# A change to a kernel

A Trainium2 kernel in raw Bass. Each change is traced through the code before it is run; then its result is given, and at the end why.

## The inputs

From the reference program:

~~~python
D_MODEL = 1024
BATCH = 1
SEQ = 2048
DEPTH = 1
DEC_BATCH = 8
DEC_SEQ = 4
PAST_LEN = 2048
PAGE_SIZE = 128
CHUNK = 128
A_GROUPS = 4
A_WIDTH = D_MODEL // 2
A_GROUP_DIM = A_WIDTH // A_GROUPS
HEAD_DIM = 64
B_HEADS = (D_MODEL // 2) // HEAD_DIM
B_KV_HEADS = 2
B_GROUP = B_HEADS // B_KV_HEADS
WINDOW = 128
ROPE_THETA = 10000.0
N_BRANCH = 2
N_GROUPS = 4
EXPERTS_PER_GROUP = 8
N_EXPERTS = N_GROUPS * EXPERTS_PER_GROUP
TOP_K = 2
EXPERT_HIDDEN = D_MODEL // 4
MOE_BLOCK = 128
EPS = 1e-6
Q_WIDTH = B_HEADS * HEAD_DIM
KV_WIDTH = B_KV_HEADS * HEAD_DIM
PROJ_SPLITS = [A_WIDTH, 2 * A_WIDTH, 2 * A_WIDTH + Q_WIDTH, 2 * A_WIDTH + Q_WIDTH + KV_WIDTH, 2 * A_WIDTH + Q_WIDTH + 2 * KV_WIDTH]
PROJ_COLS = 2 * A_WIDTH + Q_WIDTH + 2 * KV_WIDTH + N_BRANCH * D_MODEL
kernel_name = "gated_parallel_chunkmlp_swa_hmoe_step"
_drawn_inputs = setup_inputs
def setup_inputs(seed: int = 0) -> dict:
    key = jax.random.key(seed)
    ks = jax.random.split(key, 32)
    f32 = jnp.float32
    def nrm(k, shape, scale=1.0):
        return jax.random.normal(k, shape, f32) * scale
    L = DEPTH
    D = D_MODEL
    cw = min(WINDOW, PAST_LEN)
    return {
        'x_prompt': nrm(ks[0], (BATCH, SEQ, D)),
        'x_sample': nrm(ks[1], (DEC_BATCH, DEC_SEQ, D)),
        'cache_k': nrm(ks[2], (L, DEC_BATCH, cw, B_KV_HEADS, HEAD_DIM)),
        'cache_v': nrm(ks[3], (L, DEC_BATCH, cw, B_KV_HEADS, HEAD_DIM)),
        'c_prompt': nrm(ks[4], (BATCH, D)),
        'c_sample': nrm(ks[5], (DEC_BATCH, D)),
        'w_ada': nrm(ks[6], (L, D, 6 * D), 0.5 * D ** -0.5),
        'b_ada': nrm(ks[7], (L, 6 * D), 0.02),
        'norm1_g': 1.0 + nrm(ks[8], (L, D), 0.02),
        'w_in': nrm(ks[9], (L, D, PROJ_COLS), D ** -0.5),
        'ln_v_g': 1.0 + nrm(ks[10], (L, A_WIDTH), 0.02),
        'ln_v_b': nrm(ks[11], (L, A_WIDTH), 0.02),
        'w_s': nrm(ks[12], (L, A_GROUPS, CHUNK, CHUNK), CHUNK ** -0.5),
        'b_s': 1.0 + nrm(ks[13], (L, A_GROUPS, CHUNK), 0.02),
        'attn_sinks': nrm(ks[14], (L, B_HEADS), 0.5),
        'w_pa': nrm(ks[15], (L, A_WIDTH, D), A_WIDTH ** -0.5),
        'w_pb': nrm(ks[16], (L, Q_WIDTH, D), Q_WIDTH ** -0.5),
        'w_o': nrm(ks[17], (L, D, D), D ** -0.5),
        'norm2_g': 1.0 + nrm(ks[18], (L, D), 0.02),
        'w_rg': nrm(ks[19], (L, D, N_GROUPS), D ** -0.5),
        'b_rg': nrm(ks[20], (L, N_GROUPS), 0.01),
        'w_re': nrm(ks[21], (L, D, N_EXPERTS), D ** -0.5),
        'b_re': nrm(ks[22], (L, N_EXPERTS), 0.01),
        'w_gate': nrm(ks[23], (L, N_EXPERTS, D, EXPERT_HIDDEN), D ** -0.5),
        'w_up': nrm(ks[24], (L, N_EXPERTS, D, EXPERT_HIDDEN), D ** -0.5),
        'w_down': nrm(ks[25], (L, N_EXPERTS, EXPERT_HIDDEN, D), EXPERT_HIDDEN ** -0.5),
        'normf_g': 1.0 + nrm(ks[26], (D,), 0.02),
    }
def setup_inputs(seed=0):
    import zlib
    import numpy as np
    out = dict(_drawn_inputs(seed))
    spreads = {}
    factors = {'cache_k': 2.884,
     'norm1_g': 2.69,
     'ln_v_g': 2.686,
     'ln_v_b': 2.755,
     'b_s': 8.0,
     'attn_sinks': 63.882,
     'norm2_g': 5.338,
     'b_rg': 8.0,
     'b_re': 8.0,
     'normf_g': 7.669}
    for name, (base, spread) in spreads.items():
        noise = np.random.default_rng([zlib.crc32(name.encode()), seed]).standard_normal(out[name].shape)
        drawn = base * np.exp(spread * noise) if base else spread * noise
        out[name] = __import__('jax').numpy.asarray(drawn.astype(out[name].dtype))
    for name, factor in factors.items():
        out[name] = (out[name] * factor).astype(out[name].dtype)
    return out
~~~

## The kernel

This version passes the check below. Parts that the changes do not touch are left out, as marked.

~~~python
from contextlib import ExitStack
import numpy as np
import concourse.bass as bass
from concourse import mybir
F32 = mybir.dt.float32
F32R = mybir.dt.float32r
I32 = mybir.dt.int32
U32 = mybir.dt.uint32
ALU = mybir.AluOpType
ACT = mybir.ActivationFunctionType
AX_X = mybir.AxisListType.X
P = 128
D = 1024
KD = D // P
SEQ = 2048
PAST = 2048
DEC_B, DEC_T = 8, 4
MS = DEC_B * DEC_T
NT = SEQ // P
# ... lines 20 to 22 left out
HD = 64
NH = 8
NKV = 2
NC = NH // NKV
# ... lines 27 to 30 left out
HALF = HD // 2
EPS = 1e-6
MIX_COLS = 2 * AW + NH * HD + 2 * NKV * HD
# ... lines 34 to 39 left out
RING = 4
# ... lines 41 to 50 left out
def constants():
    inv = np.power(10000.0, -2.0 * np.arange(HALF) / HD).astype(np.float32)
# ... lines 53 to 75 left out
def program(nc, a, outs):
    stack = ExitStack()
    with stack:
        def dram(name, shape, dt=F32):
            return nc.dram_tensor(name, shape, dt).ap()
        s = {
# ... lines 82 to 84 left out
            "ma": dram("gated_a", (TOKENS, D)),
            "pb": dram("out_b_projected", (TOKENS, D)),
            "x1": dram("x_after_mixers", (TOKENS, D)),
            "h2": dram("h2_rows", (TOKENS, D)),
# ... lines 89 to 93 left out
        kept = {
            "counts": stack.enter_context(nc.sbuf_tensor("expert_counts", [P, NE], F32)),
            "ident": stack.enter_context(nc.sbuf_tensor("identity", [P, P], F32)),
            "c_t": stack.enter_context(nc.sbuf_tensor("silu_c_T", [P, KD, 1 + DEC_B], F32)),
        }
        with ExitStack() as weights_a:
            wa = [weights_a.enter_context(nc.sbuf_tensor(f"w_mix_{x}", [P, KD, MIX_COLS], F32R)) for x in ("hi", "lo")]
# ... lines 101 to 104 left out
        with nc.sbuf_tensor("expert_ring", [P, RING * (GU + DOWN)], F32) as ring:
# ... lines 106 to 108 left out
def tools(nc, ctx):
    def sb(name, shape, dt=F32):
        return ctx.enter_context(nc.sbuf_tensor(name, shape, dt))
# ... lines 112 to 116 left out
    def sem(name):
        used.append(nc.alloc_semaphore(name))
        return used[-1]
# ... lines 120 to 125 left out
def condition(nc, a, s, kept, wa):
# ... lines 127 to 129 left out
    BUFS = 4
    with ExitStack() as ctx:
        sb, sem = tools(nc, ctx)
# ... lines 133 to 140 left out
        raw = sb("w_mix_raw", [P, 2, MIX_COLS])
        c_in, ident_in, b_in, raw_in0, raw_in1 = [sem(n) for n in ("c_in", "ident_in", "b_ada_in", "raw_in0", "raw_in1")]
        w_in, raw_in = [sem(f"w_ada_in{n}") for n in range(BUFS)], (raw_in0, raw_in1)
# ... lines 144 to 164 left out
        def _(pool):
            for k in range(KD):
                if k >= 2:
                    pool.wait_ge(lo_ready, k - 1)
                pool.dma_start(raw[:, k % 2, :], a["w_in"][0, k * P:(k + 1) * P, 0:MIX_COLS]).then_inc(raw_in[k % 2], 16)
        @block.scalar
        def _(act):
            act.wait_ge(c_in, 32)
            nc.scalar.activation(c_tanh[:, :], c_rows[:, :], ACT.Tanh, scale=0.5).then_inc(tanhed, 1)
            for k in range(KD):
                act.wait_ge(raw_in[k % 2], 16 * (k // 2 + 1))
                nc.scalar.copy(wa[0][:, k, :], raw[:, k % 2, :]).then_inc(hi_ready, 1)
        @block.vector
        def _(dve):
# ... lines 179 to 185 left out
            for n in range(NCH):
                dve.wait_ge(hi_ready, n + 1)
                nc.vector.tensor_tensor(wa[1][:, n, :], raw[:, n % 2, :], wa[0][:, n, :].bitcast(F32),
                                        ALU.subtract).then_inc(lo_ready, 1)
# ... lines 190 to 213 left out
def three(pe, out, left, right, first=True, last=True):
# ... lines 215 to 218 left out
def sweep_mixers(nc, a, s, kept, wa, outs):
    k_prompt, v_prompt, k_sample, v_sample, chunk_v = outs[2:]
    with ExitStack() as ctx:
        sb, sem = tools(nc, ctx)
        ps = banks(nc, ctx, "mix")
        x = sb("x_rows", [P, D])
        hT = [sb(f"hT_{n}", [P, KD, P], F32R) for n in ("hi", "lo")]
# ... lines 226 to 232 left out
        qr = sb("q_rotated", [P, NC, NKV, HD])
        kr = sb("k_rotated", [P, NKV * HD])
        qT = sb("qT", [P, NC, P])
        kT = sb("kT_prev_cur", [P, 2, P])
        vv = sb("v_prev_cur_next", [P, 3, NKV * HD])
# ... lines 238 to 243 left out
        rope = sb("rope_rows", [P, 2 * HD])
# ... lines 245 to 293 left out
        def _(sp):
# ... lines 295 to 364 left out
            for t, src in ((ck, "cache_k"), (cv, "cache_v")):
                sp.dma_start(t, a[src][0].rearrange("b r g d -> r b (g d)")).then_inc(cache_in, 16)
# ... lines 367 to 428 left out
        def _(act):
# ... lines 430 to 432 left out
            def high(i, m, first=False):
# ... lines 434 to 437 left out
                for n in range(2):
                    last = nc.scalar.copy(hT[0][:, 4 * n:4 * n + 4, 0:m],
                                          ps[n][:, :].rearrange("p (k m) -> p k m", m=P)[:, :, 0:m])
                last.then_inc(hi_ready, 1)
            def keep_k(i):
                act.wait_ge(scored, i + 1)
                nc.scalar.copy(kT[:, 0, :], kT[:, 1, :]).then_inc(k_moved, 1)
            def keep_v(i, first):
                if not first:
                    act.wait_ge(pv_done, i)
                nc.scalar.copy(vv[:, 0, :], vv[:, 1, :]).then_inc(v_moved, 1)
                act.wait_ge(v_moved, i * 2 + 1)
                nc.scalar.copy(vv[:, 1, :], vv[:, 2, :]).then_inc(v_moved, 1)
            def back_probs(i):
                act.wait_ge(p_turned, i + 1)
                for n in (6, 7):
                    last = nc.scalar.copy(pT[:, 4 * n - 16:4 * n - 12, :], ps[n][:, :].rearrange("p (k m) -> p k m", m=P))
                last.then_inc(pT_a, 1)
            def back_out(i):
# ... lines 457 to 459 left out
                nc.scalar.copy(obT[:, 0, :], ps[4][:, :]).then_inc(obT_hi, 1)
            def values(i, m, first):
# ... lines 462 to 464 left out
                nc.scalar.copy(vv[0:m, 2, :], ps[2][0:m, 128:256]).then_inc(vb_ready, 1)
# ... lines 466 to 468 left out
            def turned(i, m, first):
                act.wait_ge(qk_turned, i + 1)
                nc.scalar.copy(qT[:, :, 0:m], ps[0][:, :].rearrange("p (k m) -> p k m", m=P)[:, :, 0:m]).then_inc(qT_ready, 1)
                if not first:
                    act.wait_ge(k_moved, i)
                nc.scalar.copy(kT[:, 1, 0:m], ps[1][:, 0:m]).then_inc(kT_ready, 1)
# ... lines 475 to 479 left out
            def out_a(i, m, first):
# ... lines 481 to 483 left out
                view = lambda t: t.rearrange("p (k m) -> p k m", m=P)[:, :, 0:m]
                nc.scalar.copy(view(oaT[:, 0, :]), view(ps[2][:, :])).then_inc(oaT_hi, 1)
            def softmax(i):
                for h in range(NH):
                    act.wait_ge(maxed, i * 2 + 1 + h // 4)
                    last = nc.scalar.activation(sc[:, h, :], sc[:, h, :], ACT.Exp, scale=HD ** -0.5,
                                                bias=tiny[:, 16 + h:17 + h], accum_out=tiny[:, 32 + h:33 + h])
                last = nc.scalar.activation(tiny[:, 40:48], tiny[:, 24:32], ACT.Exp).then_inc(probs, 1)
            def tile(i, first=False, m_next=P):
                values(i, P, first)
                gelu_v(i, P)
                if not first:
                    back_probs(i - 1)
                turned(i, P, first)
                if first:
                    act.wait_ge(ws_turned, 1)
                    nc.scalar.copy(wsT[:, :, :], ps[6][:, :].rearrange("p (g i) -> p g i", i=P)).then_inc(wsT_ready, 1)
                    nc.scalar.copy(wsT_s[:, :, :], ps[7][0:MS, 0:4 * MS].rearrange("p (g i) -> p g i", i=MS)).then_inc(wsT_ready, 1)
                else:
                    back_out(i - 1)
                keep_v(i, first)
                gelu_u(i, P, first)
                high(i + 1, m_next)
                out_a(i, P, first)
                softmax(i)
                keep_k(i)
# ... lines 510 to 529 left out
            for j in range(2):
                nc.scalar.activation(s_rows[:, j, :], s_rows[:, j, :], ACT.Exp, scale=HD ** -0.5,
# ... lines 532 to 535 left out
            nc.scalar.copy(obT[:, 0, :].rearrange("p (k m) -> p k m", m=P)[:, :, 0:MS], obT_f).then_inc(obT_hi, 1)
        @block.vector
        def _(dve):
# ... lines 539 to 544 left out
            def low(i, m):
                dve.wait_ge(hi_ready, i + 1)
                for n in range(2):
                    last = nc.vector.tensor_tensor(hT[1][:, 4 * n:4 * n + 4, 0:m],
                                                   ps[n][:, :].rearrange("p (k m) -> p k m", m=P)[:, :, 0:m],
                                                   hT[0][:, 4 * n:4 * n + 4, 0:m].bitcast(F32), ALU.subtract)
                last.then_inc(lo_ready, 1)
            def rotary(i, m, src, heads, done):
                w = heads * HD
                r3 = lambda t: t[0:m, 0:w].rearrange("p (h d) -> p h d", d=HD)
                co = rope[0:m, 0:HD].unsqueeze(1).to_broadcast([m, heads, HD])
                si = rope[0:m, HD:HD + HALF].unsqueeze(1).to_broadcast([m, heads, HALF])
                so = rope[0:m, HD + HALF:2 * HD].unsqueeze(1).to_broadcast([m, heads, HALF])
                nc.vector.tensor_tensor(r3(t1), r3(src), co, ALU.mult)
                nc.vector.tensor_tensor(r3(t2)[:, :, 0:HALF], r3(src)[:, :, HALF:HD], si, ALU.mult)
                nc.vector.tensor_tensor(r3(t2)[:, :, HALF:HD], r3(src)[:, :, 0:HALF], so, ALU.mult).then_inc(done, 1)
                dve.wait_ge(done, i + 1)
# ... lines 562 to 575 left out
            def norm_v(i, m, c, between=None):
# ... lines 577 to 582 left out
                nc.vector.tensor_scalar(v[0:m, :], v[0:m, :], stats[0:m, 6:7], tiny[0:m, 4:5], ALU.subtract, ALU.mult).then_inc(d_front, 1)
# ... lines 584 to 598 left out
            def low_a(i, m):
                dve.wait_ge(oaT_hi, i + 1)
                view = lambda t: t.rearrange("p (k m) -> p k m", m=P)[:, :, 0:m]
                nc.vector.tensor_tensor(view(oaT[:, 1, :]), view(ps[2][:, :]), view(oaT[:, 0, :]).bitcast(F32),
                                        ALU.subtract).then_inc(oaT_lo, 1)
            def softmax(i, mask_i, half):
# ... lines 605 to 617 left out
                nc.vector.scalar_tensor_tensor(out=at(8), in0=at(8), scalar=HD ** -0.5, in1=sink[:, heads],
# ... lines 619 to 621 left out
                nc.vector.tensor_tensor(at(24), sink[:, heads], at(8), ALU.subtract).then_inc(maxed, 1)
# ... lines 623 to 639 left out
            def low_b(i):
                dve.wait_ge(obT_hi, i + 1)
                nc.vector.tensor_tensor(obT[:, 1, :], ps[4][:, :], obT[:, 0, :].bitcast(F32), ALU.subtract).then_inc(obT_lo, 1)
            def tile(i, mask_i, first=False, m_next=P, g_next=mod):
                c = queries(i, P)
                if not first:
                    sums(i - 1)
                keys(i, P, c)
                norm_v(i, P, c, None if first else lambda: back_probs(i - 1))
                norm(i + 1, m_next, g_next)
                if not first:
                    low_b(i - 1)
                out_a(i, P, bs)
                low(i + 1, m_next)
                softmax(i, mask_i, 0)
                low_a(i, P)
                softmax(i, mask_i, 1)
# ... lines 657 to 689 left out
            nc.vector.scalar_tensor_tensor(out=tiny[:, 8:10], in0=tiny[:, 8:10], scalar=HD ** -0.5, in1=sink_s[:, :],
# ... lines 691 to 705 left out
            for g in range(NKV):
                src = ps[6][0:HD, g * P:(g + 1) * P].rearrange("p (b c t) -> p c b t", b=DEC_B, c=NC)
                last = nc.vector.tensor_copy(obT_f[g * HD:(g + 1) * HD, :, :].rearrange("p c (b t) -> p c b t", t=DEC_T), src)
            last.then_inc(smp_out, 1)
            dve.wait_ge(obT_hi, S + 1)
            view = lambda t: t.rearrange("p (k m) -> p k m", m=P)[:, :, 0:MS]
            nc.vector.tensor_tensor(view(obT[:, 1, :]), obT_f, view(obT[:, 0, :]).bitcast(F32), ALU.subtract).then_inc(obT_lo, 1)
        @block.tensor
        def _(pe):
            ident = kept["ident"]
            def turn(out, src, m=P):
                return nc.tensor.transpose(out, src, ident[0:m, 0:m])
# ... lines 718 to 730 left out
            def tile(i, m, first=False):
# ... lines 732 to 762 left out
                if not first:
# ... lines 764 to 766 left out
                    for j in range(2):
                        for g in range(NKV):
                            heads = pT[:, 2 * NC * g:2 * NC * (g + 1), :].rearrange("p (h j) q -> p h j q", j=2)[:, :, j, :]
                            last = nc.tensor.matmul(ps[4][g * HD:(g + 1) * HD, :].rearrange("p (h q) -> p h q", h=NC),
                                                    vv[:, j, g * HD:(g + 1) * HD], heads, start=(j == 0), stop=(j == 1))
# ... lines 772 to 780 left out
            def scores(i, first):
# ... lines 782 to 785 left out
                for h in (0, 4, 1, 5, 2, 6, 3, 7):
                    g, c = h // NC, h % NC
                    last = nc.tensor.matmul(ps[4 + h // 2][:, (h % 2) * 2 * P:(h % 2 + 1) * 2 * P],
                                            qT[g * HD:(g + 1) * HD, c, :],
                                            kT[g * HD:(g + 1) * HD, :, :].rearrange("p j k -> p (j k)"), start=True, stop=True)
# ... lines 791 to 822 left out
            for b in range(DEC_B):
                for g in range(NKV):
                    at = slice(g * P + b * 16, g * P + (b + 1) * 16)
                    rows = slice(g * HD, (g + 1) * HD)
# ... lines 827 to 844 left out
            for b in range(DEC_B):
                for g in range(NKV):
                    at = slice(g * P + b * 16, g * P + (b + 1) * 16)
                    cols = slice(g * HD, (g + 1) * HD)
                    nc.tensor.matmul(ps[6][0:HD, at], cv[:, b, cols], pT_s[:, at], start=True, stop=False)
                    last = nc.tensor.matmul(ps[6][0:HD, at], v_new[:, b, cols], pT2_s[:, at], start=False, stop=True)
            last.then_inc(smp_scored, 1)
def view(t, m, n):
    return t.rearrange("p (k m) -> p k m", m=P)[:, 0:n, 0:m]
def sweep_gate_a(nc, a, s, kept):
    with ExitStack() as ctx:
# ... lines 856 to 862 stand in the diff
        ma = sb("ma_rows", [P, 2, D])
        pb = sb("pb_rows", [P, 2, D])
        R = 1 + DEC_B
        PARTS = (GATE1, SHIFT2, SCALE2, GATE2)
        wc = [sb(f"w_ada_part{n}", [P, 4, 512]) for n in range(2)]
# ... lines 868 to 875 stand in the diff
        stored_ma, stored_pb = (sem("ga_st_ma0"), sem("ga_st_ma1")), (sem("ga_st_pb0"), sem("ga_st_pb1"))
        wc_in, c_ready, ada_done = (sem("ga_wc_in0"), sem("ga_wc_in1")), sem("ga_c_now"), sem("ga_ada")
        bias_in, ada_rows, ada_scaled, ada_stored = sem("ga_bias_in"), sem("ga_ada_rows"), sem("ga_ada_scaled"), sem("ga_ada_stored")
        passed = sem("ga_waits_passed")
        block = ctx.enter_context(nc.Block())
        def slices():
            for k in range(KD):
                yield a["w_in"][0, k * P:(k + 1) * P, GATE_A:GATE_A + D]
            for k in range(4):
                yield a["w_pa"][0, k * P:(k + 1) * P, :]
        @block.sync
        def _(sp):
            def load_h(i, par, m):
                src = s["hT"][bass.ds(i, 1), :, :].rearrange("o p c -> p (o c)")
                sp.dma_start(view(hb[:, par, :], m, 16).bitcast(F32), view(src, m, 16)).then_inc(tile_in[par], 16)
            def load_o(i, par, m):
                for n in range(2):
                    src = s["oT"][bass.ds(i, 1), n, :, :].rearrange("o p c -> p (o c)")
                    sp.dma_start(view(ob[:, par, n, :], m, 8).bitcast(F32), view(src, m, 8)).then_inc(tile_in[par], 16)
            def load(i, par, m, before):
                sp.wait_ge(pb_done, before)
                load_h(i, par, m)
                load_o(i, par, m)
            def load_ada(k, half, done=None):
                if done is not None:
# ... lines 901 to 922 stand in the diff
            scale2 = slice(32 * PARTS.index(SCALE2), 32 * PARTS.index(SCALE2) + R)
            sp.dma_start(gain[scale2, :], a["norm2_g"][0:1, :].to_broadcast([R, D])).then_inc(bias_in, 16)
            with sp.Fori(1, NT // 2) as p:
                for par in range(2):
                    load(p * 2 + par, par, P, p * 2 + par - 1)
                    load_ada(p, par, p * 2 + par - 1)
# ... lines 929 to 935 left out
        def _(pool):
            def store(i, par, m):
                pool.wait_ge(ma_ready, i + 1)
                pool.dma_start(s["ma"][bass.ds(i * P, m), :], ma[0:m, par, :]).then_inc(stored_ma[par], 16)
# ... lines 940 to 943 left out
                    store(p * 2 + par, par, P)
            store(NT, 0, MS)
            for par in range(2):
                pool.wait_ge(stored_ma[par], 16 * (NT // 2 + 1 - par))
                pool.wait_ge(stored_pb[par], 16 * (NT // 2 + 1 - par))
# ... lines 949 to 956 stand in the diff
                    act.wait_ge(ma_ready, i)
                for n in range(2):
                    last = nc.scalar.activation(tg[0:m, n * 512:(n + 1) * 512], ps[n][0:m, :], ACT.Tanh, scale=0.5)
                last.then_inc(tanhed, 1)
                act.wait_ge(pb_done, i + 1)
                if second is not None:
                    act.wait_ge(stored_pb[par], second)
                for n in range(2):
                    last = nc.scalar.copy(pb[0:m, par, n * 512:(n + 1) * 512], ps[4 + n][0:m, :])
                last.then_inc(pb_ready, 1)
            tile(0, 0, P, True, None)
            tile(1, 1, P, False, None)
            with act.Fori(1, NT // 2) as p:
                for par in range(2):
                    tile(p * 2 + par, par, P, False, p * 16)
            tile(NT, 0, MS, False, 16 * NT // 2)
        @block.vector
# ... lines 974 to 981 stand in the diff
                nc.vector.tensor_copy(c_now[half][:, :], kept["c_t"][:, bass.ds(k, 1), :].rearrange("p o r -> p (o r)")).then_inc(c_ready, 1)
            def tile(i, par, m, second):
                dve.wait_ge(tanhed, i + 1)
                dve.wait_ge(pa_done, i + 1)
                if second is not None:
                    dve.wait_ge(stored_ma[par], second)
                for n in range(2):
                    at = slice(n * 512, (n + 1) * 512)
                    last = nc.vector.scalar_tensor_tensor(out=ma[0:m, par, at], in0=tg[0:m, at], scalar=1.0, in1=ps[2 + n][0:m, :],
                                                          op0=ALU.add, op1=ALU.mult)
                last.then_inc(ma_ready, 1)
# ... lines 993 to 1013 left out
        def _(pe):
            def product(bank, lhs, k0, nk, m, first):
                for k in range(nk):
                    if first:
                        pe.wait_ge(raw_lo, k0 + k + 1)
                    for n in range(2):
                        last = three(nc.tensor, ps[bank + n][0:m, :], (lhs(0, k), lhs(1, k)),
                                     (w[0][:, k0 + k, n * 512:(n + 1) * 512], w[1][:, k0 + k, n * 512:(n + 1) * 512]),
                                     k == 0, k == nk - 1)
                return last
            def tile(i, par, m, landed, first):
                pe.wait_ge(tile_in[par], landed if not first else 16)
                if not first:
                    pe.wait_ge(tanhed, i)
                product(0, lambda h, k: hb[:, par, (h * KD + k) * P:(h * KD + k) * P + m], 0, KD, m, first).then_inc(gated, 1)
                if first:
                    pe.wait_ge(tile_in[par], landed)
                else:
                    pe.wait_ge(ma_ready, i)
                product(2, lambda h, k: ob[:, par, 0, (h * 4 + k) * P:(h * 4 + k) * P + m], KD, 4, m, first).then_inc(pa_done, 1)
                if not first:
                    pe.wait_ge(pb_ready, i)
                product(4, lambda h, k: ob[:, par, 1, (h * 4 + k) * P:(h * 4 + k) * P + m], KD + 4, 4, m, first).then_inc(pb_done, 1)
            def condition(i, half, landed, first=False, last=False):
                pe.wait_ge(wc_in[half], landed)
                pe.wait_ge(c_ready, i + 1)
                for j in range(4):
                    done = nc.tensor.matmul(ps[6 + half][32 * j:32 * j + R, :], c_now[half][:, :], wc[half][:, j, :],
                                            start=first, stop=last, tile_position=(0, 32 * j))
                done.then_inc(ada_done, 1)
            tile(0, 0, P, 48, True)
            condition(0, 0, 16, first=True)
            tile(1, 1, P, 48, False)
            condition(1, 1, 16, first=True)
            with pe.Fori(1, NT // 2 - 1) as p:
                for par in range(2):
                    tile(p * 2 + par, par, P, p * 48 + 48, False)
                    condition(p * 2 + par, par, p * 16 + 16)
            for par in range(2):
                tile(NT - 2 + par, par, P, 48 * (NT // 2), False)
                condition(NT - 2 + par, par, 16 * (NT // 2), last=True)
            tile(NT, 0, MS, 48 * (NT // 2 + 1), False)
def sweep_gate_b(nc, a, s, kept):
    with ExitStack() as ctx:
# ... lines 1058 to 1064 stand in the diff
        pb = sb("pb_b", [P, D])
        mb = sb("merged", [P, D])
        mT = [sb(f"merged_T_{n}", [P, D], F32R) for n in ("hi", "lo")]
# ... lines 1068 to 1074 stand in the diff
        wr = sb("w_router", [P, KD, N_GROUPS + NE])
        rb = sb("b_router", [P, N_GROUPS + NE])
        small = sb("small_b", [P, 128])
        before = sb("before", [P, P])
        ones = sb("ones", [P, P])
        half = sb("half_b", [P, 1])
        FILL = 3 * TABLE // (2 * P)
        assert 3 * TABLE % (2 * P) == 0 and FILL % 3 == 0 and FILL <= D
        empty = h2T[:, 0:FILL].bitcast(I32)
        tb = sb("rms_b", [P, 8])
        r = sb("route", [P, 256])
        idx8 = sb("route_idx", [P, 8], U32)
# ... lines 1087 to 1093 stand in the diff
        m_turned, mT_hi, mT_lo = sem("gb_m_turned"), sem("gb_mT_hi"), sem("gb_mT_lo")
        o_done, x1_step, x1_ready, x1_sumsq, root = sem("gb_o"), sem("gb_x1_step"), sem("gb_x1"), sem("gb_sumsq"), sem("gb_root")
        mean, gate1_halved, gate_weighted = sem("gb_mean"), sem("gb_ready_consts"), sem("gb_gated_b")
        h2_step, h2_ready, h2_turned, h2T_ready = sem("gb_h2_step"), sem("gb_h2"), sem("gb_h2_turned"), sem("gb_h2T")
        logits, r_step, g_diff, g_exp, v_diff, v_exp = [sem(f"gb_{n}") for n in ("logits", "r_step", "g_diff", "g_exp", "v_diff", "v_exp")]
        chosen, ranked, slot_ready = sem("gb_chosen"), sem("gb_ranked"), sem("gb_slots")
        k_step, counted = sem("gb_rank_step"), sem("gb_counted")
        stored_x1, stored_h2, scattered, filled = sem("gb_st_x1"), sem("gb_st_h2"), sem("gb_scattered"), sem("gb_filled")
        passed = sem("gb_waits_passed")
        block = ctx.enter_context(nc.Block())
# ... lines 1104 to 1113 stand in the diff
                src = s["hT"][bass.ds(i, 1), :, :].rearrange("o p c -> p (o c)")
                sp.dma_start(view(hb[:, :], m, 16).bitcast(F32), view(src, m, 16)).then_inc(h_in, 16)
            def load_m(i, m, first=False):
                if not first:
                    sp.wait_ge(merged, i)
                sp.dma_start(ma[0:m, :], s["ma"][bass.ds(i * P, m), :]).then_inc(m_in, 16)
                sp.dma_start(pb[0:m, :], s["pb"][bass.ds(i * P, m), :]).then_inc(m_in, 16)
            def load_x(i, m, first=False):
                if not first:
                    wait_apart(sp, h2_ready, i, passed)
                    sp.wait_ge(stored_x1, i * 16)
                src = a["x_prompt"][0, bass.ds(i * P, P), :] if m == P else a["x_sample"].rearrange("b t d -> (b t) d")
                sp.dma_start(x[0:m, :], src).then_inc(x_in, 16)
            def stores(i, m):
                sp.wait_ge(x1_ready, i + 1)
# ... lines 1129 to 1137 stand in the diff
                cols = slice(part * D, (part + 1) * D)
                sp.dma_start(mods[:, n, :], s["ada"][0:1, cols].to_broadcast([P, D])).then_inc(const_in, 16)
                sp.dma_start(mods_s[:, n, :], s["ada"][1:1 + DEC_B, cols].unsqueeze(1).to_broadcast([DEC_B, DEC_T, D])).then_inc(const_in, 16)
            sp.dma_start(wr[:, :, 0:N_GROUPS], a["w_rg"][0].rearrange("(k p) c -> p k c", p=P)).then_inc(const_in, 16)
            sp.dma_start(wr[:, :, N_GROUPS:], a["w_re"][0].rearrange("(k p) c -> p k c", p=P)).then_inc(const_in, 16)
            sp.dma_start(rb[:, 0:N_GROUPS], a["b_rg"][0:1, :].to_broadcast([P, N_GROUPS])).then_inc(const_in, 16)
# ... lines 1144 to 1152 stand in the diff
                load_m(i + 2, P)
                stores(i, P)
                load_x(i + 1, P)
            load_h(NT, MS)
            load_m(NT, MS)
            stores(NT - 2, P)
# ... lines 1159 to 1189 left out
                rms(i, P)
                scatter(i - 1, P)
            rms(NT, MS)
            scatter(NT - 1, P)
            scatter(NT, MS)
            pool.wait_ge(scattered, 32 * (NT + 1))
# ... lines 1196 to 1203 stand in the diff
                    act.wait_ge(merged, i)
                for n in range(2):
                    last = nc.scalar.activation(tg[0:m, n * 512:(n + 1) * 512], ps[n][0:m, :], ACT.Tanh, scale=0.5)
                last.then_inc(tanhed, 1)
            def split(i, m, first=False):
                act.wait_ge(m_turned, i + 1)
                if not first:
                    act.wait_ge(o_done, i)
                for n in range(2):
                    last = nc.scalar.copy(view(mT[0][:, n * 512:(n + 1) * 512], m, 4), view(ps[2 + n][:, :], m, 4))
                last.then_inc(mT_hi, 1)
            def square(i, m):
# ... lines 1216 to 1219 left out
                nc.scalar.activation(h2[0:m, :], x[0:m, :], ACT.Square, accum_out=tb[0:m, 0:1]).then_inc(x1_sumsq, 1)
            def h2_out(i, m):
# ... lines 1222 to 1224 left out
                for n in range(2):
                    last = nc.scalar.copy(view(h2T[:, n * 512:(n + 1) * 512], m, 4), view(ps[4 + n][:, :], m, 4))
# ... lines 1227 to 1247 left out
                frame(i)
            frame(NT - 2, m2=MS)
            frame(NT - 1, m1=MS, m2=0)
            frame(NT, m=MS, m1=0, m2=0)
            route(NT, MS)
        @block.vector
# ... lines 1254 to 1261 stand in the diff
                nc.vector.tensor_scalar(mods[:, 0, :], mods[:, 0, :], 0.5, None, ALU.mult).then_inc(gate1_halved, 1)
                nc.vector.tensor_scalar(mods_s[:, 0, :], mods_s[:, 0, :], 0.5, None, ALU.mult).then_inc(gate1_halved, 1)
                nc.vector.tensor_copy(idf[:, :], small[:, 40:41]).then_inc(gate1_halved, 1)
                dve.wait_ge(gate1_halved, 3)
            def gate(i, m, first=False):
                dve.wait_ge(tanhed, i + 1)
# ... lines 1268 to 1273 left out
                nc.vector.tensor_tensor(mb[0:m, :], tg[0:m, :], ma[0:m, :], ALU.add).then_inc(merged, 1)
            def split(i, m):
                dve.wait_ge(mT_hi, i + 1)
                for n in range(2):
                    at = slice(n * 512, (n + 1) * 512)
                    last = nc.vector.tensor_tensor(view(mT[1][:, at], m, 4), view(ps[2 + n][:, :], m, 4), view(mT[0][:, at], m, 4).bitcast(F32), ALU.subtract)
                last.then_inc(mT_lo, 1)
            def residual(i, m, g):
                dve.wait_ge(o_done, i + 1)
                dve.wait_ge(x_in, i * 16 + 16)
                for n in range(2):
                    at = slice(n * 512, (n + 1) * 512)
                    last = nc.vector.tensor_tensor(xo[0:m, at], ps[6 + n][0:m, :], g[0:m, 0, at], ALU.mult)
                last.then_inc(x1_step, 1)
                dve.wait_ge(x1_step, i + 1)
                nc.vector.tensor_tensor(x[0:m, :], x[0:m, :], xo[0:m, :], ALU.add).then_inc(x1_ready, 1)
            def norm(i, m, g):
                dve.wait_ge(root, i + 1)
                nc.vector.scalar_tensor_tensor(out=h2[0:m, :], in0=x[0:m, :], scalar=tb[0:m, 2:3], in1=g[0:m, 1, :],
                                               op0=ALU.mult, op1=ALU.mult).then_inc(h2_step, 1)
                dve.wait_ge(h2_step, i + 1)
                nc.vector.tensor_tensor(h2[0:m, :], h2[0:m, :], g[0:m, 2, :], ALU.add).then_inc(h2_ready, 1)
            def route(i, m):
# ... lines 1297 to 1308 left out
                nc.vector.tensor_scalar(r[0:m, 40:44], lg, gm, None, ALU.subtract).then_inc(g_diff, 1)
# ... lines 1310 to 1318 left out
                nc.vector.tensor_tensor(r[0:m, 49:50], r[0:m, 105:106], r[0:m, 104:105], ALU.subtract).then_inc(v_diff, 1)
# ... lines 1320 to 1383 left out
        def _(pe):
            ident = kept["ident"]
            def product(bank, lhs, k0, m, first=False):
                for k in range(KD):
                    if first:
                        pe.wait_ge(raw_lo, k0 + k + 1)
# ... lines 1390 to 1394 left out
            def gate(i, m, first=False):
# ... lines 1396 to 1398 left out
                product(0, lambda h, k: hb[:, (h * KD + k) * P:(h * KD + k) * P + m], 0, m, first).then_inc(gated, 1)
            def turn(i, m, src, bank, done):
                for k in range(KD):
                    last = nc.tensor.transpose(ps[bank + k // 4][:, (k % 4) * P:(k % 4) * P + m], src[0:m, k * P:(k + 1) * P], ident[0:m, 0:m])
                last.then_inc(done, 1)
            def turn_m(i, m):
# ... lines 1405 to 1407 left out
                turn(i, m, mb, 2, m_turned)
# ... lines 1409 to 1414 left out
            def turn_h2(i, m):
# ... lines 1416 to 1418 left out
                turn(i, m, h2, 4, h2_turned)
# ... lines 1420 to 1456 left out
GU = KD * 2 * EH
DOWN = 2 * D
def load_gate_up(sp, a, ring, e, slot, done):
    ww = ring[:, slot * GU:(slot + 1) * GU].rearrange("p (k c) -> p k c", k=KD)
    one = lambda t: t[0, bass.ds(e, 1), :, :].rearrange("o (k p) h -> p (o k) h", p=P)
    sp.dma_start(ww[:, :, 0:EH], one(a["w_gate"])).then_inc(done, 16)
    sp.dma_start(ww[:, :, EH:], one(a["w_up"])).then_inc(done, 16)
def load_down(sp, a, ring, e, slot, done):
    ww = ring[:, RING * GU + slot * DOWN:RING * GU + (slot + 1) * DOWN].rearrange("p (k c) -> p k c", k=2)
    sp.dma_start(ww, a["w_down"][0, bass.ds(e, 1), :, :].rearrange("o (k p) d -> p (o k) d", p=P)).then_inc(done, 16)
def list_blocks(nc, a, s, kept, w):
    with ExitStack() as ctx:
        sb, sem = tools(nc, ctx)
# ... lines 1470 to 1496 left out
        def _(dve):
# ... lines 1498 to 1517 left out
            step(nc.vector.tensor_tensor(f[:, 3:4], number, f[:, 1:2], ALU.subtract))
# ... lines 1519 to 1524 left out
            step(nc.vector.tensor_scalar(fi[:, 4:5], ends_i[:, NE - 1:NE], 1, None, ALU.subtract))
# ... lines 1526 to 1530 left out
def experts(nc, a, s, kept, w):
    with ExitStack() as ctx:
        sb, sem = tools(nc, ctx)
# ... lines 1534 to 1539 left out
        xT = [[sb(f"gathered_T{n}_{part}", [P, KD, P], F32R) for part in ("hi", "lo")] for n in range(2)]
        wg = [[sb(f"gate_up{n}_{part}", [P, GU], F32R) for part in ("hi", "lo")] for n in range(2)]
# ... lines 1542 to 1552 left out
        w_hi, w_lo = sem("e_w_hi"), sem("e_w_lo")
# ... lines 1554 to 1570 left out
        def _(sp):
# ... lines 1572 to 1598 left out
            def expert(g, slot, first=False):
# ... lines 1600 to 1603 left out
                wait_apart(sp, w_lo, last_block(n - RING) * 2, passed)
# ... lines 1605 to 1619 left out
            for n, e in ((0, NE - 4), (1, NE - 2)):
                wait_apart(sp, w_lo, last_block(e) * 2, passed)
# ... lines 1622 to 1624 left out
                if n == 0:
                    wait_apart(sp, w_lo, last_block(NE - 3) * 2, passed)
# ... lines 1627 to 1633 left out
        def _(pool):
            pool.wait_ge(lists_in, 32)
            pool.wait_ge(cleared, 1)
            def gather(b, slot, landed, first=False):
                if not first:
                    wait_apart(pool, x_turned, b - 1, passed)
                wait_apart(pool, idx_in[slot], landed, passed)
                pool.indirect_dma_start(out=xg[:, slot % 2, :], out_offset=None, in_=s["h2"],
# ... lines 1642 to 1648 left out
            def step(b, slot, landed):
                gather(b + 2, (slot + 2) % 4, landed)
# ... lines 1651 to 1670 left out
        def _(act):
# ... lines 1672 to 1682 left out
            def turned(b, slot):
# ... lines 1684 to 1687 left out
                for n in range(2):
                    last = nc.scalar.copy(xT[par][0][:, 4 * n:4 * n + 4, :], ps[n][:, :].rearrange("p (k m) -> p k m", m=P))
                last.then_inc(xT_hi, 1)
                tokens(b + 4, slot)
            def weights(b, par, parts=(0, 1)):
# ... lines 1693 to 1698 left out
                for n in parts:
                    nc.scalar.copy(wg[par][0][:, n * HG:(n + 1) * HG], w[:, bass.ds(slot * GU + n * HG, HG)]).then_inc(w_hi, 1)
# ... lines 1701 to 1706 left out
            def weigh(b, slot, landed, before):
# ... lines 1708 to 1710 left out
                act.wait_ge(rec_in[slot], landed)
# ... lines 1712 to 1721 left out
            def step(b, slot, landed, before):
# ... lines 1723 to 1727 left out
                weigh(b - 1, (slot - 1) % 4, landed, before)
# ... lines 1729 to 1748 left out
        def _(dve):
            nc.vector.memset(xg[:, :, :], 0.0).then_inc(cleared, 1)
            dve.wait_ge(lists_in, 32)
            def turned(b, par):
                dve.wait_ge(xT_hi, b + 1)
                for n in range(2):
                    last = nc.vector.tensor_tensor(xT[par][1][:, 4 * n:4 * n + 4, :], ps[n][:, :].rearrange("p (k m) -> p k m", m=P),
                                                   xT[par][0][:, 4 * n:4 * n + 4, :].bitcast(F32), ALU.subtract)
                last.then_inc(xT_lo, 1)
            def weights(b, par):
                slot = listed(dve, 0, b)
                for n in range(2):
                    at = slice(n * HG, (n + 1) * HG)
                    dve.wait_ge(w_hi, b * 2 + 1 + n)
                    nc.vector.tensor_tensor(wg[par][1][:, at], w[:, bass.ds(slot * GU + n * HG, HG)], wg[par][0][:, at].bitcast(F32),
                                            ALU.subtract).then_inc(w_lo, 1)
# ... lines 1765 to 1787 left out
        def _(pe):
# ... lines 1789 to 1797 left out
            def gate_up(b, par):
                pe.wait_ge(w_lo, b * 2 + 2)
# ... lines 1800 to 1842 left out
def combine(nc, a, s, kept, ring, outs):
    y_prompt, y_sample = outs[0], outs[1]
    NB = 4
    with ExitStack() as ctx:
        sb, sem = tools(nc, ctx)
# ... lines 1848 to 1859 left out
        sumsq, mean, root, done = sem("c_sumsq"), sem("c_mean"), sem("c_root"), sem("c_done")
# ... lines 1861 to 1864 left out
        def _(sp):
# ... lines 1866 to 1868 left out
            def store(i, k, dst, m):
                sp.wait_ge(done, i + 1)
# ... lines 1871 to 1896 left out
            def tile(i, k, m, first=False):
                if not first:
                    act.wait_ge(sumsq, i)
                act.wait_ge(summed, i + 1)
                nc.scalar.activation(sq[0:m, :], o[0:m, k, :], ACT.Square, accum_out=t[0:m, k, 0:1]).then_inc(sumsq, 1)
# ... lines 1902 to 1916 left out
        def _(dve):
# ... lines 1918 to 1929 left out
            def norm(i, k, m):
                dve.wait_ge(root, i + 1)
                nc.vector.scalar_tensor_tensor(out=o[0:m, k, :], in0=o[0:m, k, :], scalar=t[0:m, k, 2:3], in1=gf[0:m, :],
                                               op0=ALU.mult, op1=ALU.mult).then_inc(done, 1)
# ... lines 1934 to 1943 left out
            def tile(i, m):
                k = i % NB
                pe.wait_ge(g_in[k], i // NB * 16 + 16)
                if i >= NB:
                    pe.wait_ge(weighted, i - NB + 1)
                for h in range(2):
                    for n in range(2):
                        last = nc.tensor.matmul(ps[2 * k + h][0:m, :], ident[0:m, 0:m], g[0:m, k, n, h * 512:(h + 1) * 512],
                                                start=(n == 0), stop=(n == 1))
                last.then_inc(paired, 1)
# ... lines 1954 to 1956 left out
_INS = ["x_prompt", "x_sample", "cache_k", "cache_v", "c_prompt", "c_sample", "w_ada", "b_ada", "norm1_g", "w_in", "ln_v_g",
        "ln_v_b", "w_s", "b_s", "attn_sinks", "w_pa", "w_pb", "w_o", "norm2_g", "w_rg", "b_rg", "w_re", "b_re", "w_gate", "w_up",
        "w_down", "normf_g"]
_OUTS = [(1, SEQ, D), (DEC_B, DEC_T, D), (1, 1, WIN, NKV, HD), (1, 1, WIN, NKV, HD), (1, DEC_B, DEC_T, NKV, HD),
         (1, DEC_B, DEC_T, NKV, HD), (1, DEC_B, DEC_T, AW)]
# ... lines 1962 to 1974 left out
~~~

## The check

Each version is built for the chip and then run in the instruction-level simulator with its race detector on. The run must end, and the outputs must be finite and agree with the reference within bounds. A version can fail by a data race, a semaphore race, a deadlock, NaN or inf, wrong values, a read of memory that it has not written, or a refusal by the build. The simulator fills memory that was never written with NaN and refuses most reads of bytes that still belong to an earlier tile.

## Change 1, to the kernel above

~~~diff
--- before.py
+++ after.py
@@ -856,7 +856,10 @@
         sb, sem = tools(nc, ctx)
         ps = banks(nc, ctx, "ga")
         KW = KD + 8
-        w = [sb(f"w_a_{n}", [P, KW, D], F32R) for n in ("hi", "lo")]
+        with nc.sbuf_tensor("w_a_raw", [P, KW, D], F32) as w_raw:
+            pass
+        w_lo, w_hi = [sb(f"w_a_{n}", [P, KW, D], F32R) for n in ("lo", "hi")]
+        w = (w_hi, w_lo)
         hb = sb("h_parts", [P, 2, 2 * D], F32R)
         ob = sb("mixer_parts", [P, 2, 2, 2 * AW], F32R)
         tg = sb("tanh_rows", [P, D])
@@ -868,8 +871,8 @@
         c_now = [sb(f"c_now{n}", [P, R]) for n in range(2)]
         sums = sb("ada_late", [P, D])
         gain = sb("norm2_late", [P, D])
-        raw = (wc[1][:, 0:2, :].rearrange("p a c -> p (a c)"), wc[1][:, 2:4, :].rearrange("p a c -> p (a c)"), ma[:, 0, :], ma[:, 1, :])
-        raw_in, raw_hi, raw_lo = [sem(f"ga_raw_in{n}") for n in range(4)], sem("ga_raw_hi"), sem("ga_raw_lo")
+        raw = lambda k: w_raw[:, k, :]
+        raw_in, raw_hi, raw_lo = [sem(f"ga_raw_in{n}") for n in range(8)], sem("ga_raw_hi"), sem("ga_raw_lo")
         tile_in = (sem("ga_tile_in0"), sem("ga_tile_in1"))
         gated, pa_done, pb_done = sem("ga_gate"), sem("ga_pa"), sem("ga_pb")
         tanhed, ma_ready, pb_ready = sem("ga_tanh"), sem("ga_ma"), sem("ga_pb_rows")
@@ -901,22 +904,23 @@
                     sp.wait_ge(ada_done, done)
                 src = a["w_ada"][0, bass.ds(k * P, P), PARTS[0] * D:].rearrange("p (a c) -> p a c", a=4)
                 sp.dma_start(wc[half][:, :, :], src[:, :, half * 512:(half + 1) * 512]).then_inc(wc_in[half], 16)
-            load_h(0, 0, P)
             for k, src in enumerate(slices()):
-                if k >= 4:
-                    sp.wait_ge(raw_lo, k - 3)
-                sp.dma_start(raw[k % 4], src).then_inc(raw_in[k % 4], 16)
+                if k >= 8:
+                    sp.wait_ge(raw_hi, k - 7)
+                sp.dma_start(raw(k), src).then_inc(raw_in[k % 8], 16)
+                if k == 0:
+                    load_h(0, 0, P)
                 if k == KD:
                     load_o(0, 0, P)
             for c in range(NC):
-                sp.wait_ge(raw_lo, KD + 4 + c - 3)
+                k = KD + 4 + c
+                sp.wait_ge(raw_hi, k - 7)
                 for g in range(NKV):
                     h = g * NC + c
-                    sp.dma_start(raw[c][g * HD:(g + 1) * HD], a["w_pb"][0, h * HD:(h + 1) * HD, :]).then_inc(raw_in[c], 16)
+                    sp.dma_start(raw(k)[g * HD:(g + 1) * HD], a["w_pb"][0, h * HD:(h + 1) * HD, :]).then_inc(raw_in[k % 8], 16)
+            load_h(1, 1, P)
             load_ada(0, 0)
-            load_h(1, 1, P)
             load_o(1, 1, P)
-            sp.wait_ge(raw_lo, KW)
             load_ada(0, 1)
             for j, part in enumerate(PARTS):
                 sp.dma_start(sums[32 * j:32 * j + R, :], a["b_ada"][0:1, part * D:(part + 1) * D].to_broadcast([R, D])).then_inc(bias_in, 16)
@@ -949,8 +953,8 @@
         @block.scalar
         def _(act):
             for k in range(KW):
-                act.wait_ge(raw_in[k % 4], 16 * (k // 4 + 1) + (16 if k >= KD + 4 else 0))
-                nc.scalar.copy(w[0][:, k, :], raw[k % 4]).then_inc(raw_hi, 1)
+                act.wait_ge(raw_in[k % 8], 16 * (k // 8 + 1) + (16 if k >= KD + 4 else 0))
+                nc.scalar.copy(w[0][:, k, :], raw(k)).then_inc(raw_hi, 1)
             def tile(i, par, m, first, second):
                 act.wait_ge(gated, i + 1)
                 if not first:
@@ -974,8 +978,7 @@
         def _(dve):
             for k in range(KW):
                 dve.wait_ge(raw_hi, k + 1)
-                nc.vector.tensor_tensor(w[1][:, k, :], raw[k % 4], w[0][:, k, :].bitcast(F32), ALU.subtract).then_inc(raw_lo, 1)
-            dve.wait_ge(raw_lo, KW)
+                nc.vector.tensor_tensor(w[1][:, k, :], raw(k), w[0][:, k, :].bitcast(F32), ALU.subtract).then_inc(raw_lo, 1)
             def condition(i, k, half, before):
                 if before is not None:
                     wait_apart(dve, ada_done, before, passed)
@@ -1058,7 +1061,10 @@
         sb, sem = tools(nc, ctx)
         ps = banks(nc, ctx, "gb")
         KW = 2 * KD
-        w = [sb(f"w_b_{n}", [P, KW, D], F32R) for n in ("hi", "lo")]
+        with nc.sbuf_tensor("w_b_raw", [P, KW, D], F32) as w_raw:
+            pass
+        w_lo, w_hi = [sb(f"w_b_{n}", [P, KW, D], F32R) for n in ("lo", "hi")]
+        w = (w_hi, w_lo)
         hb = sb("h_parts_b", [P, 2 * D], F32R)
         tg = sb("tanh_b", [P, D])
         ma = sb("ma_b", [P, D])
@@ -1068,7 +1074,7 @@
         x = sb("x_b", [P, D])
         h2 = sb("h2_b", [P, D])
         xo = sb("attn_out", [P, D])
-        raw = (x, xo, mb, h2)
+        raw = lambda k: w_raw[:, k, :]
         h2T = sb("h2_T", [P, D])
         mods = sb("mod_b", [P, 3, D])
         mods_s = sb("mod_b_sample", [MS, 3, D])
@@ -1087,7 +1093,7 @@
         slots = sb("route_slots", [P, 2], U32)
         rec = sb("slot_record", [P, 2, 3], I32)
         idf = sb("token_ids_f", [P, 1])
-        raw_in, raw_hi, raw_lo = [sem(f"gb_raw_in{n}") for n in range(4)], sem("gb_raw_hi"), sem("gb_raw_lo")
+        raw_in, raw_hi, raw_lo = [sem(f"gb_raw_in{n}") for n in range(8)], sem("gb_raw_hi"), sem("gb_raw_lo")
         const_in, setup = sem("gb_const"), sem("gb_setup")
         h_in, m_in, x_in = sem("gb_h_in"), sem("gb_m_in"), sem("gb_x_in")
         gated, tanhed, merged = sem("gb_gate"), sem("gb_tanh"), sem("gb_merged")
@@ -1104,10 +1110,10 @@
         @block.sync
         def _(sp):
             def weights(k):
-                if k >= 4:
-                    sp.wait_ge(raw_lo, k - 3)
+                if k >= 8:
+                    sp.wait_ge(raw_hi, k - 7)
                 src = a["w_in"][0, k * P:(k + 1) * P, GATE_B:GATE_B + D] if k < KD else a["w_o"][0, (k - KD) * P:(k - KD + 1) * P, :]
-                sp.dma_start(raw[k % 4][:, :], src).then_inc(raw_in[k % 4], 16)
+                sp.dma_start(raw(k), src).then_inc(raw_in[k % 8], 16)
             def load_h(i, m, first=False):
                 if not first:
                     sp.wait_ge(gated, i)
@@ -1129,9 +1135,10 @@
                 sp.dma_start(s["x1"][bass.ds(i * P, m), :], x[0:m, :]).then_inc(stored_x1, 16)
                 sp.wait_ge(h2_ready, i + 1)
                 sp.dma_start(s["h2"][bass.ds(i * P, m), :], h2[0:m, :]).then_inc(stored_h2, 16)
-            load_h(0, P, True)
             for k in range(KW):
                 weights(k)
+                if k == 0:
+                    load_h(0, P, True)
                 if k == KD:
                     load_m(0, P, True)
             for n, part in enumerate((GATE1, SCALE2, SHIFT2)):
@@ -1144,9 +1151,8 @@
             sp.dma_start(rb[:, N_GROUPS:], a["b_re"][0:1, :].to_broadcast([P, NE])).then_inc(const_in, 16)
             sp.dma_start(small[:, :], a["small"]).then_inc(const_in, 16)
             sp.dma_start(before[:, :], a["before"]).then_inc(const_in, 16)
-            sp.wait_ge(raw_lo, KW)
+            load_h(1, P)
             load_x(0, P, True)
-            load_h(1, P)
             load_m(1, P)
             with sp.Fori(0, NT - 2) as i:
                 load_h(i + 2, P)
@@ -1196,8 +1202,8 @@
         @block.scalar
         def _(act):
             for k in range(KW):
-                act.wait_ge(raw_in[k % 4], 16 * (k // 4 + 1))
-                nc.scalar.copy(w[0][:, k, :], raw[k % 4][:, :]).then_inc(raw_hi, 1)
+                act.wait_ge(raw_in[k % 8], 16 * (k // 8 + 1))
+                nc.scalar.copy(w[0][:, k, :], raw(k)).then_inc(raw_hi, 1)
             def gate(i, m, first=False):
                 act.wait_ge(gated, i + 1)
                 if not first:
@@ -1254,8 +1260,7 @@
         def _(dve):
             for k in range(KW):
                 dve.wait_ge(raw_hi, k + 1)
-                nc.vector.tensor_tensor(w[1][:, k, :], raw[k % 4][:, :], w[0][:, k, :].bitcast(F32), ALU.subtract).then_inc(raw_lo, 1)
-            dve.wait_ge(raw_lo, KW)
+                nc.vector.tensor_tensor(w[1][:, k, :], raw(k), w[0][:, k, :].bitcast(F32), ALU.subtract).then_inc(raw_lo, 1)
             def constants_ready():
                 dve.wait_ge(const_in, 16 * 12)
                 dve.wait_ge(setup, 5)
~~~

### Trace

1. Hunks in order.
- Gate A allocation: `w_raw` [P, KW, D] F32 is opened and closed at once, then `w_lo` and `w_hi` F32R are opened in that order, with `w = (w_hi, w_lo)`.
- Gate A `raw`: four borrowed pieces (`wc[1]`, `ma`) become `w_raw[:, k, :]`, and `raw_in` goes from 4 to 8 semaphores.
- Gate A sync: waits on `raw_lo` become waits on `raw_hi` at lag 8. `load_h(0)` moves behind slice 0, `load_h(1)` moves ahead of `load_ada(0, 0)`, and the wait for `raw_lo` = KW goes.
- Gate A scalar: modulus 8. Gate A vector: new source, final `raw_lo` wait removed.
- Gate B: the same allocation; `raw` leaves `x, xo, mb, h2`; 8 semaphores; lag 8 on `raw_hi`; `load_h(0)` behind slice 0; `load_h(1)` ahead of `load_x(0)`; both KW waits removed; scalar and vector operands renamed.

2. Where does `w_raw` lie? It takes the next free bytes, 16·1024·4 = 65536 per partition. It is released before any other SBUF allocation, and the next allocation, `w_lo`, has the same shape and element size. With stack-like placement, `raw(k)` and `w[1][:, k, :]` are the same 4096 bytes. The swapped order ("lo" before "hi") fits that intention. `w_hi` is opened while `w_lo` is held, so it starts beyond it. At no moment are more than the two old 64 KiB arrays live from this group, so space does not grow.

3. Gate A, slot 0. SP writes `raw(0)` and raises `raw_in[0]` to 16. ACT waits `16 * (0 // 8 + 1)` = 16, reads `raw(0)`, writes `w_hi[0]` and raises `raw_hi` to 1. DVE waits `raw_hi` 1, reads `raw(0)` and `w_hi[0]`, and writes `w_lo[0]` over `raw(0)`. Could DVE overwrite bytes that ACT still reads? The increment sits on the ACT copy itself and fires at completion, so `dve.wait_ge(raw_hi, k + 1)` orders them. DVE seeing the DMA data follows through ACT.

4. Is the in-place subtract sound? Output and in0 have equal start, step and count. The Trainium skill's overlap hazard concerns partial overlap in the 2-port modes, and it states that `tensor_tensor` has no 2-port mode. Each element is read before its own write. Both inputs are SBUF with all 128 partitions, so they start in one quadrant. A 4-byte type is kept throughout, and the F32R array is still written by an F32R output.

5. Does the DMA of slot k endanger an older slot? Each k has its own bytes, so the lag only protects the semaphores. At k = 8, `sp.wait_ge(raw_hi, 1)` means ACT has passed its wait of 16 on `raw_in[0]` and finished copy 0. The next 16 can therefore meet only the wait for 32. At k = 11 the wait is `raw_hi` 4, after copy 3.

6. The `w_pb` slots: c = 0 gives k = 12, wait `raw_hi` 5, semaphore `raw_in[4]`. It holds 16 from k = 4 and gains 2·16, making 48. ACT waits 16·2 + 16 = 48. c = 3 gives k = 15, `raw_in[7]`, wait `raw_hi` 8, total 48. The pieces cover rows 0..63 and 64..127. Slots 8..11 reach 32 and are awaited at 32. The counts agree.

7. PE reads. In the first tile `pe.wait_ge(raw_lo, k0 + k + 1)` covers 1..8, 9..12 and 13..16 over its three products. `raw_lo` k+1 comes from the DVE write of `w_lo[k]`, itself after the hi copy. Tile 1 follows after all 16. The weights are ordered without the removed waits.

8. What did `sp.wait_ge(raw_lo, KW)` guard? `wc[1]` was raw space that `load_ada(0, 1)` overwrites. `raw` no longer touches `wc[1]`, so that load is free. The removed DVE wait kept `ma` writes behind raw reads; `ma` is no longer raw. PE still waits for 16 on `raw_lo`, so every increment is consumed.

9. `tile_in[0]`: `load_h(0)` gives 16 and `load_o(0)` gives 32, while PE waits 16, then 48. Could `load_o` meet the 16 early? The Trainium skill says completion is not FIFO on an issuing engine. Before, `load_h(0)` led and `load_o(0)` came after a wait of `raw_lo` 5; now it follows one slice and `load_o(0)` comes after `raw_hi` 1. Neither wait formally contains `load_h(0)`. Eight 512 KiB slice transfers lie between slice 0 and `load_o`, one fewer intervening relation than before but the same kind. This stays a small open risk. The slackened gate cannot bring the two adjacent: ACT must also have finished copy 0, and slices 1..8 are issued in between.

10. `tile_in[1]`: `load_h(1)` 16 plus `load_o(1)` 32, with only 48 awaited. Moving it past `load_ada(0, 0)` changes no sum, and it writes `hb[:, 1]`, unused by tile 0. `load_ada(0, 0)` and `(0, 1)` raise separate `wc_in` semaphores to 16, as `condition` expects.

11. Gate B counts: k = 0..7 reach 16, k = 8..15 reach 32; ACT waits `16 * (k // 8 + 1)`. The last transfer, k = 15, waits `raw_hi` 8. `h_in` gets `load_h(0)`, then `load_h(1)`, and the latter waits `gated` 1, after PE used tile 0.

12. Can the new order in gate B deadlock? `load_h(1, P)` holds SP until gate 0 ends. That gate needs `hb`, `raw_lo` 8 and slices 0..7, all issued earlier. It needs neither `x` nor later loads. `load_x(0)` then follows without a wait, and `load_m(1)` needs `merged` 1, which depends on `tanhed` and `m_in`, also issued. No cycle is visible.

13. Gate B removed waits. `x, xo, mb, h2` were raw; writes by `load_x(0)`, `residual`, `gate` and the ACT square no longer meet raw reads. The `w_o` product's call is among the lines left out; the printed `product` header and its `raw_lo, k0 + k + 1` wait are unchanged. The pool lines are left out too.

14. Semaphores: four more per phase against the 256 on the core, of which some are reserved; gate B names roughly fifty. First writes: every slot's 4096 bytes are filled by DMA on all partitions before ACT reads, so no unwritten bytes are met. The bytes reused from the previous phase belong to closed blocks.

15. Weighing: the riskiest access is DVE writing `w_lo[k]` over `raw(k)`, closed by `dve.wait_ge(raw_hi, k + 1)` and equal placement. The remaining doubts are use of a released handle in the builder and the `tile_in[0]` wait of step 9. A pass is expected.

Verdict before the run: it passes the check (chance of passing: 85 in 100).

### Result

The version failed with a semaphore race.

~~~text
SemaphoreRace: PE (I-2216) waits for semaphore $110 ga_tile_in0 >= 16, which can be met by SP (I-1876) (incremented it to 16) and also by SP (I-1887) (incremented it to 48): on hardware the wait may pass after either.
~~~

## Trying a fix

Step 9 left this open: in `ga_tile_in0 >= 16`, I-1876 matches `load_h(0, 0, P)` making 16, and I-1887 the second half of `load_o(0, 0, P)` making 48. The slackened `raw_hi` 1 covers slice 0, now issued before `load_h`, so `load_o` needs its own wait for 16.

~~~diff
--- before.py
+++ after.py
@@ -912,4 +912,5 @@
                     load_h(0, 0, P)
                 if k == KD:
+                    sp.wait_ge(tile_in[0], 16)
                     load_o(0, 0, P)
             for c in range(NC):
~~~

SP issues both halves of `load_o` only after all 16 of `load_h(0, 0, P)` have arrived. Their increments therefore follow the ones that PE counts, even if PE waits later. No total changes, and the wait needs only a DMA already issued, so it cannot close a cycle. The other reordered loads use full totals or wait for their consumer. A hidden memory race over the reused `w_raw` bytes is the main remaining risk. Chance of passing: 88 in 100.

The patched version passed the check.

The run confirms that the added `sp.wait_ge(tile_in[0], 16)` removes the race and hides no second fault that the check finds; the patched version was not run on a chip. It cures the fault with every total unchanged. It gives up some run-ahead: SP holds `load_o(0, 0, P)` and the slices behind it until `load_h(0, 0, P)` has landed. The printed code shows no second place to mend.

## Why change 1 failed

The deciding rule is drawn from the checker's message and the Trainium skill's DMA page: where DMAs share a semaphore, increments that a wait does not count must be ordered after that wait or after the increments that it counted.

Before the change, `load_o` waited for `raw_lo` 5. That shows slices 0 to 4 landed, all issued behind `load_h` on the same queue. The DMA page makes each engine's semaphore increment land after that engine's earlier writes, so those slices likely vouched for `load_h` where they ran on the same engines. Slice 0 ahead of it vouches for nothing.

A chip could be harmed: a count of 16 mixed from both loads lets PE read `hb` before it has fully landed (not run).

The trace in hindsight. Step 9 went wrong. It found the right pair and semaphore and admitted "Neither wait formally contains `load_h(0)`", then called the change "one fewer intervening relation than before but the same kind". It is not the same kind: `raw_lo` 5 shows that transfers issued after `load_h(0)` landed, while `raw_hi` 1 shows only slice 0, issued before it.

Its appeal to slices 1 to 8 lying in between treated distance on the queue as order, against the rule it had just cited. Writing down what `k - 7` = 1 proves at `if k == KD`, beside PE's wait for 16 on a semaphore that reaches 48, would have shown the race. Step 15 repeated the doubt and still forecast a pass.

The other doubt, use of the released `w_raw`, stands unchanged in the patched version, which passed. The counts of steps 5, 6 and 10 hold.

To carry over. When DMAs that share a semaphore are moved or their gate is loosened, check for every wait below the final total that the later DMA is issued only after that wait has passed, or after another wait proving the earlier one landed; transfers merely issued in between prove nothing.
